# A change to a kernel

A Trainium2 kernel in Tile. Each change is traced through the code before it is run; then its result is given, and at the end why.

## The inputs

From the reference program:

~~~python
D_MODEL = 1024
BATCH = 1
SEQ = 512
DEPTH = 2
GRID_W = 64
CTX_LEN = 256
HEAD_DIM = 64
MIX_WIDTH = D_MODEL
N_GROUPS = 4
GROUP_WIDTH = MIX_WIDTH // N_GROUPS
DIFF_HEADS = GROUP_WIDTH // HEAD_DIM
DIFF_QK_DIM = HEAD_DIM // 2
SWA_HEADS = GROUP_WIDTH // HEAD_DIM
SWA_KV_HEADS = 2
SWA_GROUP = SWA_HEADS // SWA_KV_HEADS
SWA_WINDOW = 128
SWA_BLOCK = 128
NA_HEADS = GROUP_WIDTH // HEAD_DIM
NA_ROWS_MAX = 8
NA_COLS = 16
SCONV_CH = GROUP_WIDTH
SCONV_WIDTH = 3
D_FF = 2816
FFN_CONV_WIDTH = 3
Q_BLOCK = 128
ROPE_THETA = 10000.0
EPS = 1e-6
NEG_INF = -1e30
A_Q = DIFF_HEADS * 2 * DIFF_QK_DIM
A_K = A_Q
A_V = DIFF_HEADS * HEAD_DIM
A_COLS = A_Q + A_K + A_V
B_Q = SWA_HEADS * HEAD_DIM
B_KV = SWA_KV_HEADS * HEAD_DIM
B_COLS = B_Q + 2 * B_KV
C_W = NA_HEADS * HEAD_DIM
C_COLS = 3 * C_W
D_COLS = 3 * SCONV_CH
IN_COLS = A_COLS + B_COLS + C_COLS + D_COLS
kernel_name = "hybrid_parallel_heads_diffusion_trunk"
_drawn_inputs = setup_inputs
def setup_inputs(seed: int = 0) -> dict:
    key = jax.random.key(seed)
    ks = jax.random.split(key, 24)
    f32 = jnp.float32
    nrm = lambda k, shape, s: jax.random.normal(k, shape, f32) * s
    return {
        "x": nrm(ks[0], (BATCH, SEQ, D_MODEL), 1.0),
        "c": nrm(ks[1], (BATCH, D_MODEL), 1.0),
        "ctx": nrm(ks[2], (BATCH, CTX_LEN, D_MODEL), 1.0),
        "c_ctx": nrm(ks[3], (D_MODEL,), 1.0),
        "norm_mix_w": 1.0 + nrm(ks[4], (DEPTH, D_MODEL), 0.01),
        "norm_ffn_w": 1.0 + nrm(ks[5], (DEPTH, D_MODEL), 0.01),
        "w_mod": nrm(ks[6], (DEPTH, D_MODEL, 6 * D_MODEL), 0.5 * D_MODEL ** -0.5),
        "b_mod": nrm(ks[7], (DEPTH, 6 * D_MODEL), 0.02),
        "w_in": nrm(ks[8], (DEPTH, D_MODEL, IN_COLS), D_MODEL ** -0.5),
        "w_out": nrm(ks[9], (DEPTH, MIX_WIDTH, D_MODEL), MIX_WIDTH ** -0.5),
        "diff_lambda_q1": nrm(ks[10], (DEPTH, DIFF_QK_DIM), 0.1),
        "diff_lambda_k1": nrm(ks[11], (DEPTH, DIFF_QK_DIM), 0.1),
        "diff_lambda_q2": nrm(ks[12], (DEPTH, DIFF_QK_DIM), 0.1),
        "diff_lambda_k2": nrm(ks[13], (DEPTH, DIFF_QK_DIM), 0.1),
        "diff_subln_w": 1.0 + nrm(ks[14], (DEPTH, HEAD_DIM), 0.01),
        "swa_sink": nrm(ks[15], (DEPTH, SWA_HEADS), 0.5),
        "na_rpb": nrm(ks[16], (DEPTH, NA_HEADS, 2 * NA_ROWS_MAX - 1, 2 * NA_COLS - 1), 0.02),
        "sconv_w": nrm(ks[17], (DEPTH, SCONV_WIDTH, SCONV_CH), SCONV_WIDTH ** -0.5),
        "ffn_w_up": nrm(ks[18], (DEPTH, D_MODEL, 2 * D_FF), D_MODEL ** -0.5),
        "ffn_conv_w": nrm(ks[19], (DEPTH, FFN_CONV_WIDTH, 2 * D_FF), FFN_CONV_WIDTH ** -0.5),
        "ffn_conv_b": nrm(ks[20], (DEPTH, 2 * D_FF), 0.02),
        "ffn_w_down": nrm(ks[21], (DEPTH, D_FF, D_MODEL), D_FF ** -0.5),
        "final_norm_w": 1.0 + nrm(ks[22], (D_MODEL,), 0.01),
    }
def setup_inputs(seed=0):
    import zlib
    import numpy as np
    out = dict(_drawn_inputs(seed))
    spreads = {}
    factors = {'norm_mix_w': 8.0,
     'norm_ffn_w': 64.0,
     'diff_lambda_q1': 27.044,
     'diff_lambda_k1': 32.45,
     'diff_lambda_q2': 51.648,
     'diff_lambda_k2': 40.168,
     'diff_subln_w': 64.0,
     'swa_sink': 8.0,
     'na_rpb': 64.0,
     'ffn_conv_b': 56.346,
     'final_norm_w': 31.727}
    for name, (base, spread) in spreads.items():
        noise = np.random.default_rng([zlib.crc32(name.encode()), seed]).standard_normal(out[name].shape)
        drawn = base * np.exp(spread * noise) if base else spread * noise
        out[name] = __import__('jax').numpy.asarray(drawn.astype(out[name].dtype))
    for name, factor in factors.items():
        out[name] = (out[name] * factor).astype(out[name].dtype)
    return out
~~~

## The kernel

This version passes the check below. Parts that the changes do not touch are left out, as marked.

~~~python
import math
from contextlib import ExitStack
import numpy as np
import concourse.bass as bass
import concourse.tile as tile
from concourse import mybir
F32 = mybir.dt.float32
F32R = mybir.dt.float32r
AF = mybir.ActivationFunctionType
ALU = mybir.AluOpType
AX = mybir.AxisListType
D = 1024
KT = 8
SEQ = 512
CTX = 256
T = SEQ + CTX
DEPTH = 2
DFF = 2816
NF = DFF // 128
EPS = 1e-6
NEG = -(2.0 ** 100)
BIG = 2.0 ** 64 * (1 - 2.0 ** -23)
FMAX64 = 2.0 ** 122 * (1 - 2.0 ** -18)
CHUNKS = [(0, 8), (8, 15), (15, 22)]
W0 = [0, 8, 24, 32]
CTYPE = [0, 1, 1, 2]
COFF = [16, 8, 0]
O_BMOD, O_NM, O_NF, O_CONV, O_SCONV, O_LAM, O_SUB, O_SINK = 0, 48, 56, 64, 240, 246, 374, 375
NPAR = 379
SEGS = [(0, SEQ), (SEQ, T)]
HALVES = [(0, SEQ // 2), (SEQ // 2, SEQ)]
def f32v(ap):
    return ap.bitcast(F32)
class Trunk:
    def __init__(self, tc, d, ctx):
        self.tc, self.nc, self.d, self.ctx = tc, tc.nc, d, ctx
        self.n = 0
    def pool(self, name, bufs, **kw):
        return self.tc.tile_pool(name=name, bufs=bufs, **kw)
    def build(self):
        nc, tc, d = self.nc, self.tc, self.d
        ctx = self.ctx
        self.const = ctx.enter_context(self.pool("const", 1))
        self.wp = ctx.enter_context(self.pool("wp", 1))
        self.s3 = ctx.enter_context(self.pool("s3", 16))
        self.os = ctx.enter_context(self.pool("os", 3))
        self.sm = ctx.enter_context(self.pool("sm", 1))
        self.ps = ctx.enter_context(self.pool("ps", 1, space=bass.MemoryType.PSUM))
        c = self.const
        self.silc = c.tile([128, KT, 32], F32, name="silc")
        self.par = [c.tile([128, NPAR], F32, name=f"par{l}") for l in range(DEPTH)]
        self.fin = c.tile([128, KT], F32, name="fin")
        self.mod = [c.tile([128, 48, 2], F32, name=f"mod{l}") for l in range(DEPTH)]
        self.amix = [c.tile([128, KT, 2], F32, name=f"amix{l}") for l in range(DEPTH)]
        self.affn = [c.tile([128, KT, 2], F32, name=f"affn{l}") for l in range(DEPTH)]
        self.ident = c.tile([128, 128], F32, name="ident")
        self.identr = c.tile([128, 128], F32R, name="identr")
        self.ones = c.tile([128, 32], F32, name="ones")
        self.ones64 = c.tile([128, 128], F32, name="ones64")
        self.maskb = c.tile([128, 384], F32R, name="maskb")
        self.maskc = c.tile([128, 3, 32], F32, name="maskc")
        self.epst = c.tile([128, 1], F32, name="epst")
        self.epst2 = c.tile([128, 1], F32, name="epst2")
        cc = self.sm.tile([128, KT, 2], F32, name="cc")
        nc.sync.dma_start(out=cc, in_=d["cc"])
        nc.vector.memset(self.silc, 0.0)
        nc.scalar.activation(out=self.silc[:, :, 0:2], in_=cc, func=AF.Silu)
        nc.vector.memset(self.ones, 1.0 / D)
        nc.vector.memset(self.epst, EPS)
        nc.vector.memset(self.epst2, EPS / 64)
        xd = tc.dram_tile([128, KT, T], F32, name="xspill")
        self.od = tc.dram_tile([128, KT, 2, T], F32, name="ospill")
        fes = ExitStack()
        self.ffn_pools(fes)
        nc.sync.dma_start(out=self.ident, in_=d["ident"])
        x = []
        for k in range(KT):
            x.append(self.xp.tile([128, T], F32, tag="x", name="x"))
            nc.sync.dma_start(out=x[k], in_=d["xT"][:, k])
        for l in range(DEPTH):
            nc.sync.dma_start(out=self.par[l], in_=d["par"][l])
        nc.scalar.copy(out=self.identr, in_=self.ident)
        for h in (0, 1, 4, 5, 2, 3, 6, 7):
            self.mod_half(0, h)
        nc.sync.dma_start(out=self.ones64, in_=d["ones64"])
        nc.sync.dma_start(out=self.maskc, in_=d["maskc"])
        nc.sync.dma_start(out=self.fin, in_=d["fin"])
        mb = self.wp.tile([128, 384], F32, tag="raw", bufs=3, name="mb")
        nc.sync.dma_start(out=mb, in_=d["maskb"])
        nc.scalar.copy(out=self.maskb, in_=mb)
        self.scale_vec(0, self.amix[0], O_NM, 8)
        self.slow = False
        y = self.new_y()
        for sg in SEGS:
            self.norm(x, y, sg, self.amix[0], self.mod[0][:, 0:8])
        self.slow = True
        for l in range(DEPTH):
            need = l < DEPTH - 1
            NT = T if need else SEQ
            fes.close()
# ... lines 101 to 107 left out
            self.ffn_pools(fes)
            segs = SEGS if need else HALVES
            self.scale_vec(l, self.affn[l], O_NF, 32)
            xsrc = d["xT"] if l == 0 else xd
            s = self.load_o(NT)
            x = [self.xp.tile([128, T], F32, tag="x", name="x") for _ in range(KT)]
            for m in range(KT):
                nc.sync.dma_start(out=x[m][:, :NT], in_=xsrc[:, m, :NT])
            y = None
            for sg in segs:
                self.w_out(l, s, x, sg)
                y = y or self.new_y()
                self.norm(x, y, sg, self.affn[l], self.mod[l][:, 24:32])
            todo = []
            if need:
                todo = [lambda j=j: self.mod_dve(0, j, 2) for j in range(40, 48)]
                todo += [lambda j=j: self.mod_dve(1, j, 2 if j < 16 else 1) for j in range(48)]
                self.cbc = self.cp.tile([128, 2, D], F32, name="cbc")
                nc.sync.dma_start(out=self.cbc, in_=d["cbc"])
                nc.scalar.activation(out=self.cbc, in_=self.cbc, func=AF.Silu)
            y2 = []
            def after(sg, l=l, need=need, x=x, y2=y2):
                if need:
                    if not y2:
                        self.scale_vec(l + 1, self.amix[l + 1], O_NM, 8)
                        y2.extend(self.new_y())
                    self.norm(x, y2, sg, self.amix[l + 1], self.mod[l + 1][:, 0:8])
                    if sg[1] <= SEQ:
                        for k in range(KT):
                            nc.sync.dma_start(out=xd[:, k, sg[0]:sg[1]], in_=x[k][:, sg[0]:sg[1]])
                else:
                    self.final(x, sg)
# ... lines 140 to 142 left out
    def new_y(self):
        return [tuple(self.s3.tile([128, T], F32R, tag="s3", name=n) for n in ("yh", "yl")) for _ in range(KT)]
    def mixing_pools(self, es):
        mk = lambda n, b: es.enter_context(self.pool(n, b, reuse_waits="tile"))
        self.hl = mk("hl", 4)
        self.hl2 = mk("hl2", 2)
        self.stk = mk("stk", 5)
        self.vp = mk("vp", 4)
        self.wt = mk("wt", 2)
        self.cb = mk("cb", 2)
        self.pp = mk("pp", 5)
    def ffn_pools(self, es):
        mk = lambda n, b: es.enter_context(self.pool(n, b, reuse_waits="tile"))
        self.xp = mk("xp", 8)
        self.g = mk("g", 8)
        self.cp = mk("cp", 1)
        self.u = mk("u", 6)
    def mod_half(self, l, h):
        nc = self.nc
        acc = self.ps.tile([128, 512], F32, tag="pj", bufs=2, name="macc")
        for kh in range(2):
            raw = self.wp.tile([128, 4, 256], F32, tag="raw", bufs=3, name="mraw")
            nc.sync.dma_start(out=raw, in_=self.d["wmod"][h, kh])
            for g in range(4):
                nc.tensor.matmul(acc[32 * g:32 * g + 32, 0:256], lhsT=self.silc[:, kh * 4 + g, :], rhs=raw[:, g, :],
                                 start=(kh == 0), stop=(kh == 1), tile_position=(0, 32 * g))
        ev = self.sm.tile([128, 256], F32, tag="mev", bufs=1, name="mev")
        nc.scalar.copy(out=ev[:, 0:256], in_=acc[:, 0:256])
        for s in range(2):
            nc.tensor.transpose(acc[:, 256 + s * 128:384 + s * 128], ev[:, s * 128:s * 128 + 128], self.ident)
        m = self.mod[l][:, 2 * h:2 * h + 2]
        nc.vector.tensor_reduce(
            out=m, in_=acc[:, 256:512].rearrange("p (s g r) -> p s r g", s=2, g=4)[:, :, 0:2, :], axis=AX.X, op=ALU.add)
        b = self.par[l][:, O_BMOD + 2 * h:O_BMOD + 2 * h + 2]
        for j in range(2):
            nc.vector.tensor_tensor(out=m[:, :, j], in0=m[:, :, j], in1=b, op=ALU.add)
    def mod_dve(self, l, j, kinds):
        nc = self.nc
        raw = self.cp.tile([128, D], F32, tag="mrow", bufs=2, name="mrow")
        nc.sync.dma_start(out=raw, in_=self.d["wmodt"][l, j])
        for i in range(kinds):
            junk = self.cp.tile([128, D], F32, name="junk")
            nc.vector.scalar_tensor_tensor(out=junk, in0=raw, scalar=1.0, in1=self.cbc[:, i], op0=ALU.mult,
                                           op1=ALU.mult, accum_out=self.mod[l][:, j, i:i + 1])
        b = self.par[l][:, O_BMOD + j:O_BMOD + j + 1]
        m = self.mod[l][:, j, 0:kinds]
        nc.vector.tensor_scalar(out=m, in0=m, scalar1=b, scalar2=None, op0=ALU.add)
    def scale_vec(self, l, a, o_w, m0):
        nc = self.nc
        for j in range(2 if l == 0 or m0 == 8 else 1):
            nc.vector.scalar_tensor_tensor(
                out=a[:, :, j], in0=self.mod[l][:, m0:m0 + 8, j], scalar=1.0,
                in1=self.par[l][:, o_w:o_w + 8], op0=ALU.add, op1=ALU.mult)
    def rstd_of(self, x, a, b):
# ... lines 197 to 200 left out
        for k in range(KT):
            sq = self.u.tile([128, T], F32, tag="u", name="sq")
# ... lines 203 to 208 left out
        ms = self.ps.tile([128, 512], F32, tag="pv", bufs=1, name="ms")
        for g in range(4):
            nc.tensor.matmul(ms[32 * g:32 * g + 32, :w], lhsT=self.ones, rhs=acc[:, g * w:g * w + w],
                             start=True, stop=True, tile_position=(0, 32 * g))
        r = self.sm.tile([128, 128], F32, tag="rstd", bufs=1, name="rstd")
        nc.scalar.activation(out=r[:, :w], in_=ms[:, :w], func=AF.Sqrt, bias=self.epst)
        nc.vector.reciprocal(out=r[:, :w], in_=r[:, :w])
        rb = self.ps.tile([128, 512], F32, tag="tp", bufs=1, name="rb")
        for g in range(4):
            nc.tensor.matmul(rb[:, g * w:g * w + w], lhsT=self.ident[:, 32 * g:32 * g + 1].broadcast_to([128, 128]),
                             rhs=r[:, :w], start=True, stop=True)
        return rb
    def norm(self, x, y, sg, A, sh):
        nc = self.nc
        a, b = sg
        n = b - a
        j = 0 if b <= SEQ else 1
        r = self.rstd_of(x, a, b)
        for k in range(KT):
            t = self.u.tile([128, T], F32, tag="u", name="yt")
            yh, yl = y[k]
            nc.vector.scalar_tensor_tensor(out=t[:, :n], in0=x[k][:, a:b], scalar=A[:, k, j:j + 1],
                                           in1=r[:, :n], op0=ALU.mult, op1=ALU.mult)
            nc.scalar.activation(out=yh[:, a:b], in_=t[:, :n], func=AF.Identity, bias=sh[:, k, j:j + 1])
            if self.slow and k % 2:
                nc.gpsimd.tensor_scalar(out=t[:, :n], in0=t[:, :n], scalar1=sh[:, k, j:j + 1], scalar2=None, op0=ALU.add)
                nc.gpsimd.tensor_tensor(out=yl[:, a:b], in0=t[:, :n], in1=f32v(yh[:, a:b]), op=ALU.subtract)
            else:
                nc.vector.scalar_tensor_tensor(out=yl[:, a:b], in0=t[:, :n], scalar=sh[:, k, j:j + 1],
                                               in1=f32v(yh[:, a:b]), op0=ALU.add, op1=ALU.subtract)
    def final(self, x, sg):
        nc = self.nc
        a, b = sg
        n = b - a
        r = self.rstd_of(x, a, b)
        for k in range(KT):
            t = self.u.tile([128, T], F32, tag="u", name="ot")
            nc.vector.scalar_tensor_tensor(out=t[:, :n], in0=x[k][:, a:b], scalar=self.fin[:, k:k + 1],
                                           in1=r[:, :n], op0=ALU.mult, op1=ALU.mult)
            nc.sync.dma_start(out=self.d["out"][:, k, a:b], in_=t[:, :n])
    def weights(self, src, kk, fast=False):
        nc = self.nc
        raw = self.wp.tile([128, kk, 128], F32, tag="raw", bufs=3, name="raw")
        nc.sync.dma_start(out=raw, in_=src)
        wh = self.wp.tile([128, kk, 128], F32R, tag="wh", bufs=2, name="wh")
        wl = self.wp.tile([128, kk, 128], F32R, tag="wl", bufs=2, name="wl")
        nc.scalar.copy(out=wh, in_=raw)
        (nc.vector if fast else nc.gpsimd).tensor_tensor(out=wl, in0=raw, in1=f32v(wh), op=ALU.subtract)
        return wh, wl
    def product(self, ps, w, y, a, b):
        nc = self.nc
        wh, wl = w
        n = len(y)
        for k in range(n):
            yh, yl = y[k]
            nc.tensor.matmul(ps, lhsT=wh[:, k, :], rhs=yh[:, a:b], start=(k == 0), stop=False)
            nc.tensor.matmul(ps, lhsT=wh[:, k, :], rhs=yl[:, a:b], start=False, stop=False)
            nc.tensor.matmul(ps, lhsT=wl[:, k, :], rhs=yh[:, a:b], start=False, stop=(k == n - 1))
    def project(self, l, u, y, segs):
        w = self.weights(self.d["win"][l, u], KT)
        out = []
        for a, b in segs:
            p = self.ps.tile([128, 512], F32, tag="pj", bufs=2, name="pj")
            self.product(p[:, :b - a], w, y, a, b)
            out.append((p, a, b))
        if self.todo:
            self.todo.pop(0)()
        return out
    def evac(self, pr, scale=1.0):
        t = self.hl.tile([128, T], F32, tag="hl", name="ev")
        for p, a, b in pr:
            self.nc.scalar.activation(out=t[:, a:b], in_=p[:, :b - a], func=AF.Copy, scale=scale)
        return t
    def rotate(self, t, kind):
        nc = self.nc
        step = 8 if kind == 0 else 16
        mask = [i ^ step for i in range(32)]
        s = self.hl.tile([128, T], F32, tag="hl", name="rot")
        tab = self.wp.tile([128, 2, SEQ], F32, tag="raw", bufs=3, name="rope")
        nc.sync.dma_start(out=tab, in_=self.d["rope"][kind])
        nc.vector.stream_shuffle(out=s[:, :SEQ], in_=t[:, :SEQ], mask=mask)
        nc.gpsimd.tensor_tensor(out=t[:, :SEQ], in0=t[:, :SEQ], in1=tab[:, 0], op=ALU.mult)
        nc.vector.tensor_tensor(out=s[:, :SEQ], in0=s[:, :SEQ], in1=tab[:, 1], op=ALU.mult)
        nc.vector.tensor_tensor(out=t[:, :SEQ], in0=t[:, :SEQ], in1=s[:, :SEQ], op=ALU.add)
    def split(self, t, NT):
        nc = self.nc
        hl = self.hl2.tile([128, 2, T], F32R, tag="hl2", name="hl2")
        nc.scalar.copy(out=hl[:, 0, :NT], in_=t[:, :NT])
        nc.vector.tensor_tensor(out=hl[:, 1, :NT], in0=t[:, :NT], in1=f32v(hl[:, 0, :NT]), op=ALU.subtract)
        return hl
    def stash(self, t, NT):
        hl = self.split(t, NT)
        self.n += 1
        scr = self.tc.dram_tile([2, 128, T], F32, name=f"qk{self.n}")
        self.nc.sync.dma_start(out=scr[:, :, :NT].rearrange("s p t -> p s t"), in_=f32v(hl[:, :, :NT]))
        return scr
    def stack(self, pieces, NT):
        s = self.stk.tile([128, 2, T], F32R, tag="stk", name="stk")
        o = 0
        for src in pieces:
            n = src.shape[0]
            self.nc.sync.dma_start(out=f32v(s[o:o + n, :, :NT]), in_=src)
            o += n
        return s
    def v_tiles(self, t, blocks, vh, vl, dup=False):
        nc = self.nc
        nb = len(blocks)
        for i0 in range(0, nb, 4):
            n = min(4, nb - i0)
            tp = self.ps.tile([128, 512], F32, tag="pj", bufs=2, name="vtp")
# ... lines 319 to 331 left out
    def small(self, name, w=1):
        return self.sm.tile([128, w], F32, tag="small", bufs=40, name=name)
    def soft(self, reg, nk, sink=None):
# ... lines 335 to 341 left out
        p = self.pp.tile([128, T], F32, tag="p", name="p")
# ... lines 343 to 351 left out
        nc.vector.reciprocal(out=r, in_=s)
        return p, r
    def values(self, ps, vs):
        nc = self.nc
        nkt = len(vs)
        o = self.ps.tile([128, 512], F32, tag="pv", bufs=1, name="pv")
        for k0 in range(0, nkt, 2):
            n = min(2, nkt - k0)
            tp = self.ps.tile([128, 512], F32, tag="tp", bufs=1, name="wtp")
# ... lines 361 to 364 left out
            wh = self.wt.tile([128, 512], F32R, tag="wth", name="wth")
            wl = self.wt.tile([128, 512], F32R, tag="wtl", name="wtl")
# ... lines 367 to 375 left out
        return o
    def scores(self, reg, q, ks, last=True):
        for i, k in enumerate(ks):
            self.nc.tensor.matmul(reg, lhsT=q, rhs=k, start=(i == 0), stop=(last and i == len(ks) - 1))
    def put(self, o, ot, q0, q1):
        nc = self.nc
        nc.scalar.copy(out=ot[0:64, q0:q1], in_=o[0:64, 0:128])
        nc.vector.tensor_copy(out=ot[64:128, q0:q1], in_=o[64:128, 128:256])
    def mixing(self, l, y, need, todo):
        qs = SEGS if need else SEGS[:1]
        NQ = T if need else SEQ
        self.l, self.y, self.qs, self.NQ, self.todo = l, y, qs, NQ, todo
        self.neg_lambda(l)
        self.kept = {}
        def mix(attn, prep, n_attn, n_prep):
            done = 0
            for i, _ in enumerate(attn):
                while done * n_attn < (i + 1) * n_prep and next(prep, 0) != 0:
                    done += 1
            for _ in prep:
                pass
        def chain(*gens):
            for g in gens:
                yield from g
        nt = NQ // 128
        A = [GroupA(self, P) for P in range(2)]
        B = GroupB(self)
        C = [GroupC(self, P) for P in range(2)]
        Dg = [GroupD(self, j) for j in range(2)]
        for _ in A[0].prep():
# ... lines 406 to 416 left out
        while self.todo:
            self.todo.pop(0)()
    def keep(self, k, ot):
        if k >= 5:
            self.kept[k] = ot
            return
        hl = self.split(ot, self.NQ)
        self.nc.sync.dma_start(out=self.od[:, k, :, :self.NQ], in_=f32v(hl[:, :, :self.NQ]))
    def neg_lambda(self, l):
# ... lines 426 to 429 left out
        for i in range(2):
            pr = self.sm.tile([128, 32], F32, tag="lp", bufs=2, name="lp")
            a = par[:, O_LAM + 64 * i:O_LAM + 64 * i + 32]
            b = par[:, O_LAM + 64 * i + 32:O_LAM + 64 * i + 64]
            nc.vector.tensor_tensor(out=pr, in0=a, in1=b, op=ALU.mult)
            s = self.small("ls")
            nc.vector.tensor_reduce(out=s, in_=pr, axis=AX.X, op=ALU.add)
            ex = self.small("lx")
            nc.scalar.activation(out=ex, in_=s, func=AF.Exp)
            e.append(ex)
        self.nlam = self.sm.tile([128, 1], F32, tag="nlam", bufs=1, name="nlam")
        nc.vector.tensor_tensor(out=self.nlam, in0=e[1], in1=e[0], op=ALU.subtract)
        nc.vector.tensor_scalar(out=self.nlam, in0=self.nlam, scalar1=init, scalar2=None, op0=ALU.subtract)
        self.sublw = self.sm.tile([128, 1], F32, tag="sublw", bufs=1, name="sublw")
        nc.vector.tensor_scalar(out=self.sublw, in0=par[:, O_SUB:O_SUB + 1], scalar1=(1.0 - init) / 8, scalar2=None, op0=ALU.mult)
    def load_o(self, NT):
        nc = self.nc
        s = []
        for k in range(KT):
            g = self.g.tile([128, 2, T], F32R, tag="g", name="og")
            if k in self.kept:
                o = self.kept[k]
                nc.scalar.copy(out=g[:, 0, :NT], in_=o[:, :NT])
                nc.vector.tensor_tensor(out=g[:, 1, :NT], in0=o[:, :NT], in1=f32v(g[:, 0, :NT]), op=ALU.subtract)
            else:
                nc.sync.dma_start(out=f32v(g[:, :, :NT]), in_=self.od[:, k, :, :NT])
            s.append((g[:, 0], g[:, 1]))
        return s
    def residual(self, p, x, gate, m, a, b):
        self.nc.vector.scalar_tensor_tensor(out=x[m][:, a:b], in0=p[:, :b - a],
                                            scalar=gate[:, m, (0 if b <= SEQ else 1):(1 if b <= SEQ else 2)],
                                            in1=x[m][:, a:b], op0=ALU.mult, op1=ALU.add)
    def w_out(self, l, s, x, sg):
        a, b = sg
        for m in range(KT):
            w = self.weights(self.d["wout"][l, m], KT, b - a == 256 and m % 2 == 0)
            p = self.ps.tile([128, 512], F32, tag="pj", bufs=2, name="po")
            self.product(p[:, :b - a], w, s, a, b)
            self.residual(p, x, self.mod[l][:, 16:24], m, a, b)
    def up(self, l, i, gv, y, psegs, segs, NT):
        nc = self.nc
        w = self.weights(self.d["wup"][l, i, gv], KT)
        p = self.ps.tile([128, 1024], F32, tag="sc", bufs=2, name="pu")
        for a, b in psegs:
            self.product(p[:, a:b], w, y, a, b)
        c0 = O_CONV + 4 * (i + NF * gv)
        cw = self.par[l][:, c0:c0 + 4]
        u = self.u.tile([128, T], F32, tag="u", name="up")
        nc.scalar.activation(out=u[:, :NT], in_=p[:, :NT], func=AF.Identity, scale=cw[:, 1:2], bias=cw[:, 3:4])
        for a, b in segs:
            nc.vector.scalar_tensor_tensor(out=u[:, a + 1:b], in0=p[:, a:b - 1], scalar=cw[:, 0:1],
                                           in1=u[:, a + 1:b], op0=ALU.mult, op1=ALU.add)
        for a, b in segs:
            nc.vector.scalar_tensor_tensor(out=u[:, a:b - 1], in0=p[:, a + 1:b], scalar=cw[:, 2:3],
                                           in1=u[:, a:b - 1], op0=ALU.mult, op1=ALU.add)
        return u
    def ffn(self, l, x, y, segs, todo, after):
        nc = self.nc
        NT = segs[-1][1]
        cseg = SEGS if NT == T else SEGS[:1]
        gate = self.mod[l][:, 40:48]
        for k0, k1 in CHUNKS:
            G = []
            for i in range(k0, k1):
                pseg = segs if i == 0 else cseg
                ug = self.up(l, i, 0, y, pseg, cseg, NT)
                nc.scalar.activation(out=ug[:, :NT], in_=ug[:, :NT], func=AF.Silu)
                uv = self.up(l, i, 1, y, pseg, cseg, NT)
                nc.gpsimd.tensor_tensor(out=uv[:, :NT], in0=ug[:, :NT], in1=uv[:, :NT], op=ALU.mult)
                gt = self.g.tile([128, 2, T], F32R, tag="g", name="g")
                nc.scalar.copy(out=gt[:, 0, :NT], in_=uv[:, :NT])
                nc.gpsimd.tensor_tensor(out=gt[:, 1, :NT], in0=uv[:, :NT], in1=f32v(gt[:, 0, :NT]), op=ALU.subtract)
                G.append((gt[:, 0], gt[:, 1]))
                for _ in range(2):
                    if todo:
                        todo.pop(0)()
            sweeps = [[sg] for sg in segs] if k1 == NF else [cseg]
            for sweep in sweeps:
                for m in range(KT):
                    w = self.weights(self.d["wdn"][l, m, :, k0:k1], k1 - k0, sweep[0][1] - sweep[0][0] == 256 and m % 2 == 0)
                    for a, b in sweep:
                        p = self.ps.tile([128, 512], F32, tag="pj", bufs=2, name="pd")
                        self.product(p[:, :b - a], w, G, a, b)
                        self.residual(p, x, gate, m, a, b)
                    if todo and m % 2:
                        todo.pop(0)()
                if k1 == NF:
                    after(sweep[0])
class Group:
    def __init__(self, K):
        self.K, self.nc, self.l, self.y, self.qs, self.NQ = K, K.nc, K.l, K.y, K.qs, K.NQ
    def out_tile(self, name):
        return self.K.os.tile([128, T], F32, tag="o", name=name)
    def qk(self, u, segs, scale, kind=None):
        K = self.K
        t = K.evac(K.project(self.l, u, self.y, segs), scale)
        if kind is not None:
            K.rotate(t, kind)
        return K.stash(t, segs[-1][1])
    def q64(self, scr):
        return self.K.stack([scr[s, :, :self.NQ].rearrange("(g d) t -> d g t", d=64) for s in range(2)], self.NQ)
    def k64(self, scr, j):
        src = scr[:, 64 * j:64 * j + 64].rearrange("s d t -> d s t")
        return self.K.stack([src, src], T)
class GroupA(Group):
    def __init__(self, K, P):
        super().__init__(K)
        self.P = P
    def prep(self):
        K, P = self.K, self.P
        self.qscr = self.qk(P, self.qs, 32 ** -0.5, 0)
        yield 1
        self.kscr = self.qk(2 + P, SEGS, 1.0, 0)
        yield 1
        t = K.evac(K.project(self.l, 4 + P, self.y, SEGS))
        v = K.vp.tile([128, 2, 6, 128], F32R, tag="v", name="va")
        K.v_tiles(t, [t[:, i * 128:i * 128 + 128] for i in range(6)], v[:, 0], v[:, 1])
        self.v = v
        yield 1
    def load(self):
        self.st = []
        for scr, parts, NT in ((self.qscr, (0, 0, 1, 1), self.NQ), (self.kscr, (0, 1, 0, 1), T)):
            self.st.append([self.K.stack([scr[s, 64 * hh:64 * hh + 64, :NT].rearrange("(m d) t -> d m t", d=32)
                                          for s in parts], NT) for hh in range(2)])
    def attend(self):
        K, nc, v = self.K, self.nc, self.v
        qst, kst = self.st
        NQ = self.NQ
        ot = self.out_tile("oa")
        for i in range(NQ // 128):
            lo, hi = (0, T) if i < 4 else (SEQ, T)
            nk = hi - lo
            ws = []
            for hh in range(2):
                pr = []
                for m in range(2):
                    sc = K.ps.tile([128, 1024], F32, tag="sc", bufs=2, name="sca")
                    q = qst[hh][:, m, i * 128:i * 128 + 128]
                    for a, b in SEGS:
                        if a >= lo:
                            K.scores(sc[:, a:b], q, [kst[hh][:, m, a:b]])
                    pr.append(K.soft(sc[:, lo:hi], nk))
                (p1, r1), (p2, r2) = pr
                c2 = K.small("c2")
                nc.vector.tensor_tensor(out=c2, in0=r2, in1=K.nlam, op=ALU.mult)
                nc.scalar.activation(out=p1[:, :nk], in_=p1[:, :nk], func=AF.Copy, scale=r1)
                nc.vector.scalar_tensor_tensor(out=p1[:, :nk], in0=p2[:, :nk], scalar=c2, in1=p1[:, :nk],
                                               op0=ALU.mult, op1=ALU.add)
                ws.append(p1)
            ov = K.values(ws, [(v[:, 0, k], v[:, 1, k]) for k in range(lo // 128, 6)])
            K.put(ov, ot, i * 128, i * 128 + 128)
            if i == NQ // 128 - 1:
                self.norm(ot)
                K.keep(self.P, ot)
            yield 1
    def norm(self, ot):
        K, nc, NQ = self.K, self.nc, self.NQ
        sq = K.pp.tile([128, T], F32, tag="p", name="asq")
        nc.vector.tensor_scalar(out=sq[:, :NQ], in0=ot[:, :NQ], scalar1=BIG, scalar2=-BIG, op0=ALU.min, op1=ALU.max)
        nc.scalar.activation(out=sq[:, :NQ], in_=sq[:, :NQ], func=AF.Square)
        ms = K.ps.tile([128, 1024], F32, tag="sc", bufs=2, name="ams")
        for a, b in self.qs:
            nc.tensor.matmul(ms[:, a:b], lhsT=K.ones64, rhs=sq[:, a:b], start=True, stop=True)
        nc.vector.tensor_scalar(out=sq[:, :NQ], in0=ms[:, :NQ], scalar1=2.0 ** 122, scalar2=None, op0=ALU.min)
        r = K.pp.tile([128, T], F32, tag="p", name="arstd")
        nc.scalar.activation(out=r[:, :NQ], in_=sq[:, :NQ], func=AF.Sqrt, scale=1.0 / 64, bias=K.epst2)
        nc.vector.reciprocal(out=r[:, :NQ], in_=r[:, :NQ])
        nc.vector.scalar_tensor_tensor(out=r[:, :NQ], in0=sq[:, :NQ], scalar=FMAX64, in1=r[:, :NQ],
                                       op0=ALU.is_lt, op1=ALU.mult)
        nc.vector.scalar_tensor_tensor(out=ot[:, :NQ], in0=ot[:, :NQ], scalar=K.sublw, in1=r[:, :NQ],
                                       op0=ALU.mult, op1=ALU.mult)
class GroupB(Group):
    def prep(self):
        K = self.K
        self.kscr = self.qk(8, SEGS, 1.0, 1)
        yield 1
        t = K.evac(K.project(self.l, 9, self.y, SEGS))
        self.v = [K.vp.tile([128, 6, 2, 2, 64], F32R, tag="v", name="vb") for _ in range(2)]
        K.v_tiles(t, [t[:, i * 128:i * 128 + 128] for i in range(6)], *self.v, dup=True)
        yield 1
        self.qscr = []
        for j in range(2):
            self.qscr.append(self.qk(6 + j, self.qs, 0.125, 1))
            yield 1
    def load(self):
        self.kst, self.qst = [None] * 2, [None] * 2
        for j in range(2):
            self.kst[j] = self.k64(self.kscr, j)
            self.qst[j] = self.q64(self.qscr[j])
    def attend(self):
        K, nc, l, NQ = self.K, self.nc, self.l, self.NQ
        vh, vl = self.v
        for j in range(2):
            kst, qst = self.kst[j], self.qst[j]
            ot = self.out_tile("ob")
            for i in range(NQ // 128):
                if i < 4:
                    b0, b1 = max(i - 1, 0), min(i + 1, 3)
                    nl = (b1 - b0 + 1) * 128
                    kts = [4, 5] + list(range(b0, b1 + 1))
                else:
                    nl, kts = 0, [4, 5]
                nk = CTX + nl
                ws = []
                for g in range(2):
                    sc = K.ps.tile([128, 1024], F32, tag="sc", bufs=2, name="scb")
                    q = qst[:, g, i * 128:i * 128 + 128]
                    K.scores(sc[:, 256:512], q, [kst[:, s, SEQ:T] for s in range(2)])
                    if nl:
                        reg = sc[:, 512:512 + nl]
                        sl = slice(b0 * 128, b0 * 128 + nl)
                        K.scores(reg, q, [kst[:, s, sl] for s in range(2)], last=False)
# ... lines 642 to 652 left out
class GroupC(Group):
    def __init__(self, K, P):
        super().__init__(K)
        self.P = P
    def prep(self):
        K, nc, P, l, y = self.K, self.nc, self.P, self.l, self.y
        pr = K.project(l, 10 + P, y, self.qs)
        t = K.hl.tile([128, T], F32, tag="hl", name="qc")
        for p, a, b in pr:
            if a == 0:
                nc.scalar.activation(out=t[:, :SEQ].rearrange("p (i r c) -> p r i c", i=4, r=8),
                                     in_=p.rearrange("p (r i c) -> p r i c", r=8, i=4), func=AF.Copy, scale=0.125)
            else:
                nc.scalar.activation(out=t[:, a:b], in_=p[:, :b - a], func=AF.Copy, scale=0.125)
        self.qscr = K.stash(t, self.NQ)
        yield 1
        self.kscr = self.qk(12 + P, SEGS, 1.0)
        yield 1
        (pl, _, _), (pc, _, _) = K.project(l, 14 + P, y, SEGS)
        wins = [K.hl.tile([128, T], F32, tag="hl", name="vw") for _ in range(2)]
        grid = pl.rearrange("p (r c) -> p r c", c=64)
        nc.scalar.copy(out=wins[0][:, SEQ:T], in_=pc[:, :CTX])
        blocks = [wins[0][:, SEQ + 128 * b:SEQ + 128 * b + 128] for b in range(2)]
        for i in range(4):
            dst = wins[i // 2][:, (i % 2) * 256:(i % 2) * 256 + 256]
            (nc.scalar.copy if i % 2 else nc.vector.tensor_copy)(
                out=dst.rearrange("p (r u) -> p r u", u=32), in_=grid[:, :, W0[i]:W0[i] + 32])
            blocks += [dst[:, 0:128], dst[:, 128:256]]
        self.v = [K.vp.tile([128, 10, 128], F32R, tag="v", name="vc") for _ in range(2)]
        K.v_tiles(None, blocks, *self.v)
        yield 1
    def load(self):
        K, nc = self.K, self.nc
        self.qst = self.q64(self.qscr)
        self.kst = [self.k64(self.kscr, g) for g in range(2)]
        self.rpb = []
        for g in range(2):
            raw = K.cb.tile([128, 8, 48], F32, tag="rpb", name="rpb")
            nc.sync.dma_start(out=raw, in_=K.d["rpb"][self.l, 2 * self.P + g])
            self.rpb.append(raw)
    def bias(self, raw, ty):
        K, nc = self.K, self.nc
        f = K.cb.tile([128, 8, 32], F32, tag="bf", bufs=1, name="bf")
        for r in range(8):
            nc.gpsimd.tensor_tensor(out=f[:, r], in0=raw[:, r, COFF[ty]:COFF[ty] + 32],
                                    in1=K.maskc[:, ty], op=ALU.add)
        bh = K.cb.tile([128, 8, 32], F32R, tag="bh", bufs=3, name="bh")
        bl = K.cb.tile([128, 8, 32], F32R, tag="bl", bufs=3, name="bl")
        nc.scalar.copy(out=bh, in_=f)
        nc.gpsimd.tensor_tensor(out=bl, in0=f, in1=f32v(bh), op=ALU.subtract)
        return bh, bl
    def attend(self):
        K, nc, NQ = self.K, self.nc, self.NQ
        vh, vl = self.v
        ot = self.out_tile("oc")
        ogrid = ot[:, :SEQ].rearrange("p (r c) -> p r c", c=64)
        for i in range(NQ // 128):
# ... lines 710 to 712 left out
            for g in range(2):
                sc = K.ps.tile([128, 1024], F32, tag="sc", bufs=2, name="scc")
# ... lines 715 to 740 left out
class GroupD(Group):
    def __init__(self, K, j):
        super().__init__(K)
        self.j = j
    def prep(self):
        K, nc, l, j, y, qs, NQ = self.K, self.nc, self.l, self.j, self.y, self.qs, self.NQ
        w = K.par[l][:, O_SCONV + 3 * j:O_SCONV + 3 * j + 3]
        cg = K.evac(K.project(l, 18 + j, y, qs))
        yield 1
        z = K.hl.tile([128, T], F32, tag="hl", name="z")
        for p, a, b in K.project(l, 20 + j, y, qs):
            nc.vector.tensor_tensor(out=z[:, a:b], in0=p[:, :b - a], in1=cg[:, a:b], op=ALU.mult)
        cv = K.hl.tile([128, T], F32, tag="hl", name="cv")
        nc.scalar.activation(out=cv[:, :NQ], in_=z[:, :NQ], func=AF.Copy, scale=w[:, 1:2])
        for a, b in qs:
            nc.vector.scalar_tensor_tensor(out=cv[:, a + 1:b], in0=z[:, a:b - 1], scalar=w[:, 0:1],
                                           in1=cv[:, a + 1:b], op0=ALU.mult, op1=ALU.add)
            nc.vector.scalar_tensor_tensor(out=cv[:, a:b - 1], in0=z[:, a + 1:b], scalar=w[:, 2:3],
                                           in1=cv[:, a:b - 1], op0=ALU.mult, op1=ALU.add)
        yield 1
        ot = self.out_tile("od")
        for p, a, b in K.project(l, 16 + j, y, qs):
            nc.vector.tensor_tensor(out=ot[:, a:b], in0=p[:, :b - a], in1=cv[:, a:b], op=ALU.mult)
        K.keep(6 + j, ot)
        yield 1
def _tables():
    f = np.float32
    t = np.arange(SEQ)
    rows, cols = (t // 64).astype(f), (t % 64).astype(f)
    rope = np.zeros((2, 128, 2, SEQ), f)
    for kind, dim in ((0, 32), (1, 64)):
        quarter = dim // 4
        freqs = (f(10000.0) ** (-(np.arange(quarter, dtype=f) / f(quarter)))).astype(f)
        for p in range(128):
            i = p % dim
            pos = rows if i < dim // 2 else cols
            j = i % (dim // 2)
            ang = pos * freqs[j % quarter]
            rope[kind, p, 0] = np.cos(ang)
            rope[kind, p, 1] = -np.sin(ang) if j < quarter else np.sin(ang)
    maskb = np.zeros((128, 384), f)
    q, j = np.arange(128)[:, None], np.arange(128)[None, :]
    maskb[:, 0:128] = np.where(j >= q, 0.0, NEG)
    maskb[:, 256:384] = np.where(j <= q, 0.0, NEG)
    maskc = np.zeros((128, 3, 32), f)
    c = np.arange(128) % 16
    for ty, i in ((0, 0), (1, 1), (2, 3)):
        cq = 16 * i + c[:, None]
        ck = W0[i] + np.arange(32)[None, :]
        st = np.clip(cq - 8, 0, 48)
        maskc[:, ty] = np.where((ck >= st) & (ck < st + 16), 0.0, NEG)
    ones64 = np.zeros((128, 128), f)
    ones64[0:64, 0:64] = 1.0 / 64
    ones64[64:, 64:] = 1.0 / 64
    return dict(rope=rope, maskb=maskb, maskc=maskc, ones64=ones64, ident=np.eye(128, dtype=f))
def _layout(i):
    A = {k: np.asarray(v) for k, v in i.items()}
    L = DEPTH
    r = {}
    xt = np.concatenate([A["x"][0].T, A["ctx"][0].T], axis=1)
    r["xT"] = xt.reshape(KT, 128, T).transpose(1, 0, 2)
    r["cc"] = np.stack([A["c"][0], A["c_ctx"]], -1).reshape(KT, 128, 2).transpose(1, 0, 2)
    r["cbc"] = np.broadcast_to(np.stack([A["c"][0], A["c_ctx"]])[None], (128, 2, D))
    r["wmod"] = A["w_mod"][0].reshape(2, 4, 128, 24, 256).transpose(3, 0, 2, 1, 4)[:20]
    r["wmodt"] = A["w_mod"].reshape(L, D, 48, 128).transpose(0, 2, 3, 1)
    r["win"] = A["w_in"].reshape(L, KT, 128, 22, 128).transpose(0, 3, 2, 1, 4)
    r["wout"] = A["w_out"].reshape(L, KT, 128, KT, 128).transpose(0, 3, 2, 1, 4)
    r["wup"] = A["ffn_w_up"].reshape(L, KT, 128, 2, NF, 128).transpose(0, 4, 3, 2, 1, 5)
    r["wdn"] = A["ffn_w_down"].reshape(L, NF, 128, KT, 128).transpose(0, 3, 2, 1, 4)
    par = np.zeros((L, 128, NPAR), np.float32)
    fm = lambda a: a.reshape(-1, 128).T
    for l in range(L):
        par[l, :, O_BMOD:O_BMOD + 48] = fm(A["b_mod"][l])
        par[l, :, O_NM:O_NM + 8] = fm(A["norm_mix_w"][l])
        par[l, :, O_NF:O_NF + 8] = fm(A["norm_ffn_w"][l])
        cw = np.concatenate([A["ffn_conv_w"][l], A["ffn_conv_b"][l][None]], 0)
        par[l, :, O_CONV:O_CONV + 176] = cw.reshape(4, 44, 128).transpose(2, 1, 0).reshape(128, 176)
        par[l, :, O_SCONV:O_SCONV + 6] = A["sconv_w"][l].reshape(3, 2, 128).transpose(2, 1, 0).reshape(128, 6)
        lam = np.concatenate([A[f"diff_lambda_{n}"][l] for n in ("q1", "k1", "q2", "k2")])
        par[l, :, O_LAM:O_LAM + 128] = lam[None]
        par[l, :, O_SUB] = np.concatenate([A["diff_subln_w"][l]] * 2)
        par[l, :, O_SINK:O_SINK + 4] = A["swa_sink"][l][None]
    r["par"] = par
    r["fin"] = fm(A["final_norm_w"])
    rr, cq = np.arange(128) // 16, np.arange(128) % 16
    ri = np.arange(8)[None, :] - rr[:, None] + 7
    ci = np.clip(np.arange(48)[None, :] - cq[:, None] - 1, 0, 30)
    r["rpb"] = A["na_rpb"][:, :, ri[:, :, None], ci[:, None, :]]
    r.update(_tables())
    return {k: np.ascontiguousarray(v) for k, v in r.items()}
def kernel(**inputs):
    import concourse.bacc as bacc
    from concourse.bass_utils import run_bass_kernel_spmd
    arrays = _layout(inputs)
    nc = bacc.Bacc("TRN2", target_bir_lowering=False, num_devices=1)
    d = {}
    for name, a in arrays.items():
        d[name] = nc.dram_tensor(f"in_{name}", a.shape, mybir.dt.from_np(a.dtype), kind="ExternalInput").ap()
    d["out"] = nc.dram_tensor("out", (128, KT, SEQ), F32, kind="ExternalOutput").ap()
# ... lines 840 to 845 left out
~~~

## The check

Each version is built for the chip and then run in the instruction-level simulator with its race detector on. The run must end, and the outputs must be finite and agree with the reference within bounds. A version can fail by a data race, a semaphore race, a deadlock, NaN or inf, wrong values, a read of memory that it has not written, or a refusal by the build. The simulator fills memory that was never written with NaN and refuses most reads of bytes that still belong to an earlier tile. Tile gives a tile its slot at its first write; tiles of one tag take their slots in the order in which the code first writes them, while other ready work may be reordered; a deadlock over slots is found when the kernel is built.

## Change 1, to the kernel above

~~~diff
--- before.py
+++ after.py
@@ -29,12 +29,15 @@
 NPAR = 379
 SEGS = [(0, SEQ), (SEQ, T)]
 HALVES = [(0, SEQ // 2), (SEQ // 2, SEQ)]
+AHEAD = 2
 def f32v(ap):
     return ap.bitcast(F32)
 class Trunk:
     def __init__(self, tc, d, ctx):
         self.tc, self.nc, self.d, self.ctx = tc, tc.nc, d, ctx
         self.n = 0
+        self.units = self.unit_order()
+        self.ahead = []
     def pool(self, name, bufs, **kw):
         return self.tc.tile_pool(name=name, bufs=bufs, **kw)
     def build(self):
@@ -56,7 +59,7 @@
         self.ident = c.tile([128, 128], F32, name="ident")
         self.identr = c.tile([128, 128], F32R, name="identr")
         self.ones = c.tile([128, 32], F32, name="ones")
-        self.ones64 = c.tile([128, 128], F32, name="ones64")
+        self.heads = c.tile([128, 160], F32, name="heads")
         self.maskb = c.tile([128, 384], F32R, name="maskb")
         self.maskc = c.tile([128, 3, 32], F32, name="maskc")
         self.epst = c.tile([128, 1], F32, name="epst")
@@ -82,7 +85,7 @@
         nc.scalar.copy(out=self.identr, in_=self.ident)
         for h in (0, 1, 4, 5, 2, 3, 6, 7):
             self.mod_half(0, h)
-        nc.sync.dma_start(out=self.ones64, in_=d["ones64"])
+        nc.sync.dma_start(out=self.heads, in_=d["heads"])
         nc.sync.dma_start(out=self.maskc, in_=d["maskc"])
         nc.sync.dma_start(out=self.fin, in_=d["fin"])
         mb = self.wp.tile([128, 384], F32, tag="raw", bufs=3, name="mb")
@@ -246,10 +249,41 @@
             nc.vector.scalar_tensor_tensor(out=t[:, :n], in0=x[k][:, a:b], scalar=self.fin[:, k:k + 1],
                                            in1=r[:, :n], op0=ALU.mult, op1=ALU.mult)
             nc.sync.dma_start(out=self.d["out"][:, k, a:b], in_=t[:, :n])
-    def weights(self, src, kk, fast=False):
-        nc = self.nc
-        raw = self.wp.tile([128, kk, 128], F32, tag="raw", bufs=3, name="raw")
-        nc.sync.dma_start(out=raw, in_=src)
+    def unit_order(self):
+        for l in range(DEPTH):
+            for u in (0, 2, 4, 1, 3, 5, 8, 9, 6, 7, 10, 12, 14, 11, 13, 15, 18, 20, 16, 19, 21, 17):
+                yield ("win", l, u)
+            segs = SEGS if l < DEPTH - 1 else HALVES
+            for _ in segs:
+                for m in range(KT):
+                    yield ("wout", l, m)
+            for k0, k1 in CHUNKS:
+                for i in range(k0, k1):
+                    for gv in range(2):
+                        yield ("wup", l, i, gv)
+                for _ in range(len(segs) if k1 == NF else 1):
+                    for m in range(KT):
+                        yield ("wdn", l, m, k0, k1)
+    def prefetch(self, depth):
+        while len(self.ahead) < depth:
+            u = next(self.units, None)
+            if u is None:
+                return
+            src = self.d[u[0]][u[1], u[2]]
+            if u[0] == "wup":
+                src = src[u[3]]
+            elif u[0] == "wdn":
+                src = src[:, u[3]:u[4]]
+            raw = self.wp.tile([128, src.shape[1], 128], F32, tag="raw", bufs=3, name="raw")
+            self.nc.sync.dma_start(out=raw, in_=src)
+            self.ahead.append((u, raw))
+    def weights(self, unit, fast=False):
+        nc = self.nc
+        self.prefetch(1)
+        u, raw = self.ahead.pop(0)
+        assert u == unit, (u, unit)
+        kk = raw.shape[1]
+        self.prefetch(AHEAD)
         wh = self.wp.tile([128, kk, 128], F32R, tag="wh", bufs=2, name="wh")
         wl = self.wp.tile([128, kk, 128], F32R, tag="wl", bufs=2, name="wl")
         nc.scalar.copy(out=wh, in_=raw)
@@ -265,7 +299,7 @@
             nc.tensor.matmul(ps, lhsT=wh[:, k, :], rhs=yl[:, a:b], start=False, stop=False)
             nc.tensor.matmul(ps, lhsT=wl[:, k, :], rhs=yh[:, a:b], start=False, stop=(k == n - 1))
     def project(self, l, u, y, segs):
-        w = self.weights(self.d["win"][l, u], KT)
+        w = self.weights(("win", l, u))
         out = []
         for a, b in segs:
             p = self.ps.tile([128, 512], F32, tag="pj", bufs=2, name="pj")
@@ -462,13 +496,13 @@
     def w_out(self, l, s, x, sg):
         a, b = sg
         for m in range(KT):
-            w = self.weights(self.d["wout"][l, m], KT, b - a == 256 and m % 2 == 0)
+            w = self.weights(("wout", l, m), b - a == 256 and m % 2 == 0)
             p = self.ps.tile([128, 512], F32, tag="pj", bufs=2, name="po")
             self.product(p[:, :b - a], w, s, a, b)
             self.residual(p, x, self.mod[l][:, 16:24], m, a, b)
     def up(self, l, i, gv, y, psegs, segs, NT):
         nc = self.nc
-        w = self.weights(self.d["wup"][l, i, gv], KT)
+        w = self.weights(("wup", l, i, gv))
         p = self.ps.tile([128, 1024], F32, tag="sc", bufs=2, name="pu")
         for a, b in psegs:
             self.product(p[:, a:b], w, y, a, b)
@@ -506,7 +540,7 @@
             sweeps = [[sg] for sg in segs] if k1 == NF else [cseg]
             for sweep in sweeps:
                 for m in range(KT):
-                    w = self.weights(self.d["wdn"][l, m, :, k0:k1], k1 - k0, sweep[0][1] - sweep[0][0] == 256 and m % 2 == 0)
+                    w = self.weights(("wdn", l, m, k0, k1), sweep[0][1] - sweep[0][0] == 256 and m % 2 == 0)
                     for a, b in sweep:
                         p = self.ps.tile([128, 512], F32, tag="pj", bufs=2, name="pd")
                         self.product(p[:, :b - a], w, G, a, b)
@@ -587,17 +621,24 @@
         sq = K.pp.tile([128, T], F32, tag="p", name="asq")
         nc.vector.tensor_scalar(out=sq[:, :NQ], in0=ot[:, :NQ], scalar1=BIG, scalar2=-BIG, op0=ALU.min, op1=ALU.max)
         nc.scalar.activation(out=sq[:, :NQ], in_=sq[:, :NQ], func=AF.Square)
+        w = NQ // 4
         ms = K.ps.tile([128, 1024], F32, tag="sc", bufs=2, name="ams")
-        for a, b in self.qs:
-            nc.tensor.matmul(ms[:, a:b], lhsT=K.ones64, rhs=sq[:, a:b], start=True, stop=True)
-        nc.vector.tensor_scalar(out=sq[:, :NQ], in0=ms[:, :NQ], scalar1=2.0 ** 122, scalar2=None, op0=ALU.min)
-        r = K.pp.tile([128, T], F32, tag="p", name="arstd")
-        nc.scalar.activation(out=r[:, :NQ], in_=sq[:, :NQ], func=AF.Sqrt, scale=1.0 / 64, bias=K.epst2)
-        nc.vector.reciprocal(out=r[:, :NQ], in_=r[:, :NQ])
-        nc.vector.scalar_tensor_tensor(out=r[:, :NQ], in0=sq[:, :NQ], scalar=FMAX64, in1=r[:, :NQ],
-                                       op0=ALU.is_lt, op1=ALU.mult)
-        nc.vector.scalar_tensor_tensor(out=ot[:, :NQ], in0=ot[:, :NQ], scalar=K.sublw, in1=r[:, :NQ],
-                                       op0=ALU.mult, op1=ALU.mult)
+        for g in range(4):
+            nc.tensor.matmul(ms[32 * g:32 * g + 32, :w], lhsT=K.heads[:, 0:32], rhs=sq[:, g * w:g * w + w],
+                             start=True, stop=True, tile_position=(0, 32 * g))
+        t = K.pp.tile([128, T], F32, tag="p", name="arstd")
+        m, r = t[:, 0:w], t[:, T // 2:T // 2 + w]
+        nc.vector.tensor_scalar(out=m, in0=ms[:, :w], scalar1=2.0 ** 122, scalar2=None, op0=ALU.min)
+        nc.scalar.activation(out=r, in_=m, func=AF.Sqrt, scale=1.0 / 64, bias=K.epst2)
+        nc.vector.reciprocal(out=r, in_=r)
+        nc.vector.scalar_tensor_tensor(out=r, in0=m, scalar=FMAX64, in1=r, op0=ALU.is_lt, op1=ALU.mult)
+        rb = K.ps.tile([128, 1024], F32, tag="sc", bufs=2, name="arb")
+        for g in range(4):
+            nc.tensor.matmul(rb[:, g * 256:g * 256 + w], lhsT=K.heads[32 * g:32 * g + 32, 32:160],
+                             rhs=r[32 * g:32 * g + 32], start=True, stop=True, tile_position=(32 * g, 0))
+        nc.vector.scalar_tensor_tensor(
+            out=ot[:, :NQ].rearrange("p (g w) -> p g w", g=4), in0=ot[:, :NQ].rearrange("p (g w) -> p g w", g=4),
+            scalar=K.sublw, in1=rb.rearrange("p (g w) -> p g w", g=4)[:, :, :w], op0=ALU.mult, op1=ALU.mult)
 class GroupB(Group):
     def prep(self):
         K = self.K
@@ -789,10 +830,11 @@
         ck = W0[i] + np.arange(32)[None, :]
         st = np.clip(cq - 8, 0, 48)
         maskc[:, ty] = np.where((ck >= st) & (ck < st + 16), 0.0, NEG)
-    ones64 = np.zeros((128, 128), f)
-    ones64[0:64, 0:64] = 1.0 / 64
-    ones64[64:, 64:] = 1.0 / 64
-    return dict(rope=rope, maskb=maskb, maskc=maskc, ones64=ones64, ident=np.eye(128, dtype=f))
+    heads = np.zeros((128, 160), f)
+    for h in range(2):
+        heads[64 * h:64 * h + 64, 16 * h:16 * h + 16] = 1.0 / 64
+        heads[16 * h::32, 32 + 64 * h:96 + 64 * h] = 1.0
+    return dict(rope=rope, maskb=maskb, maskc=maskc, heads=heads, ident=np.eye(128, dtype=f))
 def _layout(i):
     A = {k: np.asarray(v) for k, v in i.items()}
     L = DEPTH
~~~

### Trace

1. The hunks, in order.
 - `AHEAD = 2`, `self.units`, `self.ahead`: Python state only.
 - Const tile `ones64` [128,128] becomes `heads` [128,160], loaded from `d["heads"]`.
 - `unit_order`, `prefetch` and a new `weights(unit, fast)`: tag `raw` (3 slots) of pool `wp`.
 - `project`, `w_out`, `up` and `ffn`: calls renamed to unit tuples.
 - `GroupA.norm`: column-tiled sums into `ms`, statistics in one `p` tile, row-tiled broadcast into `rb`. Tag `sc`, two banks per tile.
 - `_tables`: builds `heads` in place of `ones64`.

2. Const tile. It grows from 512 to 640 bytes per partition, which is small. `_tables` returns `heads`, `_layout` copies it through `r.update(_tables())`, and the printed `kernel` loop makes a DRAM tensor for each name. `nc.sync.dma_start(out=self.heads, in_=d["heads"])` writes all 160 columns before the mixing. The only printed readers of `ones64` were in the replaced norm; closed as far as the print shows.

3. Does the unit order meet the assert `u == unit`?
 - `GroupA.prep` takes P, 2+P, 4+P: 0,2,4 and 1,3,5.
 - B takes 8, 9, 6, 7.
 - C takes 10+P, 12+P, 14+P: 10,12,14 and 11,13,15.
 - D takes 18+j, 20+j, 16+j: 18,20,16 and 19,21,17.
 - The generator lists exactly these runs. The order between groups after `A[0].prep()` lies in left-out lines of `mixing`; `chain` consumes generators one after another, which is compatible, but the group order itself is unseen.
 - `w_out` runs 8 units per segment, two segments in each layer. `up` runs gv 0 then 1 for every i. The down sweeps are one for the first two chunks and `len(segs)` for the last. The generator repeats the same loops, taking the unprinted `ffn` call to pass `segs`.

4. Source shapes.
 - `win` [l,u] gives [128,8,128], and `wout` the same.
 - `wup` [l,i] gives [2,128,8,128]; `src[u[3]]` selects gv and leaves [128,8,128].
 - `wdn` [l,m] gives [128,22,128]; `src[:, 8:15]` gives [128,7,128].
 - `kk = raw.shape[1]` is then 8 or 7, and `wh`, `wl` match. The indexing holds.

5. Can three `raw` slots deadlock with two tiles held ahead?
 - First call: `prefetch(1)` writes U0, it is popped, and `prefetch(2)` writes U1 and U2. All three slots are held, and the earlier `mraw` and `mb` tiles are read by earlier code.
 - U0 is read by `wh` and `wl`, neither of which needs another `raw` tile. `rotate` then writes its table into the freed slot, and that table's readers depend on U0's product only.
 - Next call: U1 is popped and U3 is written. It can take the table's slot, whose readers are all earlier in the code.
 - A `mod_half` run from `todo` would use the one remaining slot twice; the first half's matmuls read it before the second DMA needs it.
 - Middle trip, `up` i=10: the popped tile and two ahead make three, and the new one takes the previous unit's slot. Last trip: `next(self.units, None)` returns None and the list drains.
 - Every slot wait points to readers that do not depend on the waiting write, so no cycle forms. The prefetched sources are inputs that nothing writes, so moving the reads earlier is harmless.

6. First matmuls of the norm. With NQ=768, w=192; with NQ=512, w=128.
 - `ms[32 * g:32 * g + 32, :w]` with `lhsT=K.heads[:, 0:32]` has K=128 and M=32, at column tile 32g. The four outputs share one bank but occupy four different quadrants.
 - The PSUM page of the Trainium skill says column tiles may access one bank at once on disjoint partitions, and that the bits clear per bank and quadrant. No conflict arises here.
 - All 128 rows of columns 0..w are written: rows 32g+0..15 hold head 0, and rows 32g+16..31 hold head 1.

7. Statistics. `m` is columns 0..191 and `r` is columns 384..575 of one 768-wide tile, so they are disjoint. Every row is finite: `m` is capped at 2^122 and the square root has `epst2` added. `is_lt` reads `m` against FMAX64 and multiplies `r` element for element in place. The `p` tag still gets two tiles per norm.

8. Broadcast values. `heads[16h::32, 32+64h:96+64h] = 1.0` sets rows 32g and 32g+16 in each row group. Output partition p of head h therefore receives `r[32g+16h]` once, and the zero weights meet finite values. Arithmetic is right, provided that the four writes land.

9. Where do the four broadcasts land, and do they run apart?
 - The lines are `rb[:, g * 256:g * 256 + w]`, `lhsT=K.heads[32 * g:32 * g + 32, 32:160]`, `tile_position=(32 * g, 0)`.
 - `rb` is 1024 fp32 wide, that is two banks of 512. g=0 writes columns 0..191 and g=1 writes 256..447, both in the tile's first bank. g=2 writes 512..703 and g=3 writes 768..959, both in its second.
 - Each has M=128, so each writes all four quadrants. Thus g=0 and g=1 are different row tiles (rows 0..31 and 32..63) writing one bank in the same quadrants. The pair g=2, g=3 does the same, and layer 1 with w=128 gives the same banks.

10. Does anything order the pair?
 - Both are TensorE instructions with ready operands, issued back to back: the same `r`, the same `heads`, disjoint output columns. No semaphore stands between two instructions of one engine here.
 - The TensorE page of the Trainium skill states that matmuls on different row groups run concurrently, starting about 4 ns apart. Completing in program order does not stop their writes overlapping in time.
 - The PSUM page says different row tiles may not access one bank at the same time, that software must synchronise them, and that such writes raise PSUM_COLLISION at four or more columns per matmul. Here each has 128 or 192 columns.
 - Disjoint columns do not help, because the conflict is by bank and quadrant. The older broadcast in `rstd_of` differs: it passes all 128 partitions of `r` as one K=128 matmul per slice, so no two row tiles exist there.

11. Remaining places. The last vector instruction reads `ot` from SBUF and one PSUM tensor `rb`, with views [128,4,w] of equal shape; columns 192..255 of each block are never read, so the unwritten gaps stay out. `sc` still gives two slots of two banks, and `ms` is released once `m` is made. `norm` is in place on `ot`, element for element. These close.

12. Weighing. Prefetch and unit order hold on the printed lines, and the values of the norm are right. The fault met first is in the first `GroupA.norm` of layer 0: row tiles 0 and 32 write the same PSUM bank and quadrants with nothing between them, and rows 64 and 96 repeat it in the next bank. It recurs on each norm. The forecast is a PSUM bank conflict reported as a data race; the remaining doubt is whether the detector treats adjacent row tiles on one queue as unordered.

Verdict before the run: it fails with a data race (chance of passing: 17 in 100).

### Result

The version failed with a data race.

~~~text
PsumBankConflict: PSUM bank conflict (core 0): PE WRITE(arb_1590) and the earlier PE WRITE(arb_1590) both use PSUM bank 6, partitions 0-31, and nothing orders them: the earlier instruction is PE instruction #715 and engine PE is only synchronized with PE instructions through #709. PSUM collision: two Tensor Engine matmuls from different row tiles (stationary operands at SBUF partitions 0 and 32, tiling mode 32x128) write the same PSUM bank quadrant (partitions 0-127 and 0-127) without ordering. The PE array runs different row tiles of one tiling mode concurrently; on trn2 this is NRT error 1004 (PSUM_COLLISION) at 4 or more fp32 columns per matmul and silently wrong sums at 1-2 columns.
Prior Instruction I-1591 :  PE Matmult wait:S[DVE_49]>=223 out=[dt.float32@arb_1590_set:[[1024, 128], [1, 192]]] in=[dt.float32@arstd_1585_set+384:[[768, 32], [1, 192]], dt.float32@heads_86_set+32:[[160, 32], [1, 128]]] start_tensor_calc=True stop_tensor_calc=True tile_size=(32, 128) tile_position=(0, 0) 
Current Instruction I-1592 :  PE Matmult out=[dt.float32@arb_1590_set+256:[[1024, 128], [1, 192]]] in=[dt.float32@arstd_1585_set+24960:[[768, 32], [1, 192]], dt.float32@heads_86_set+5152:[[160, 32], [1, 128]]] start_tensor_calc=True stop_tensor_calc=True tile_size=(32, 128) tile_position=(32, 0) 
~~~

## Trying a fix

Steps 9 and 10 found this: instructions I-1591 and I-1592 are g=0 and g=1 in arb_1590, at element offsets 0 and 256 of bank 6, from row tiles 0 and 32. Each row tile needs its own bank, so four banks in all.

~~~diff
--- before.py
+++ after.py
@@ -633,11 +633,14 @@
         nc.vector.reciprocal(out=r, in_=r)
         nc.vector.scalar_tensor_tensor(out=r, in0=m, scalar=FMAX64, in1=r, op0=ALU.is_lt, op1=ALU.mult)
-        rb = K.ps.tile([128, 1024], F32, tag="sc", bufs=2, name="arb")
-        for g in range(4):
-            nc.tensor.matmul(rb[:, g * 256:g * 256 + w], lhsT=K.heads[32 * g:32 * g + 32, 32:160],
-                             rhs=r[32 * g:32 * g + 32], start=True, stop=True, tile_position=(32 * g, 0))
-        nc.vector.scalar_tensor_tensor(
-            out=ot[:, :NQ].rearrange("p (g w) -> p g w", g=4), in0=ot[:, :NQ].rearrange("p (g w) -> p g w", g=4),
-            scalar=K.sublw, in1=rb.rearrange("p (g w) -> p g w", g=4)[:, :, :w], op0=ALU.mult, op1=ALU.mult)
+        for h in range(2):
+            rb = K.ps.tile([128, 1024], F32, tag="sc", bufs=2, name="arb")
+            for s in range(2):
+                g = 2 * h + s
+                nc.tensor.matmul(rb[:, s * 512:s * 512 + w], lhsT=K.heads[32 * g:32 * g + 32, 32:160],
+                                 rhs=r[32 * g:32 * g + 32], start=True, stop=True, tile_position=(32 * g, 0))
+            o = ot[:, 2 * h * w:2 * h * w + 2 * w].rearrange("p (g w) -> p g w", g=2)
+            nc.vector.scalar_tensor_tensor(
+                out=o, in0=o, scalar=K.sublw, in1=rb.rearrange("p (g w) -> p g w", g=2)[:, :, :w],
+                op0=ALU.mult, op1=ALU.mult)
 class GroupB(Group):
     def prep(self):
~~~

Two `arb` tiles of two banks give the four row tiles four different banks. The second tile takes the slot of `ms`, whose only reader made `m` earlier, so no slot cycle forms and PSUM does not grow. Each vector instruction covers 2w columns of `ot`, so both cover NQ exactly and read written columns only. The remaining risk is a fault elsewhere that this early stop hid, likely small after the trace of the prefetch. Chance of passing: 88 in 100.

The patched version passed the check.

The pass confirms in the simulator that four banks suffice; the patched version was not run on a chip. It cures the fault and keeps the row tiles. It gives up one combined instruction for two and takes a third `sc` tile per norm, after `ms` and the first `arb`.

"Each row tile needs its own bank" is too strong: ordering would also do. That the second tile takes the slot of `ms` is not certain: `ms` is already read before the first.

## Why change 1 failed

The deciding rule is in the Trainium skill's PSUM page: different row tiles may not access one bank at the same time, and software must order them. Before the change, the norm's sums and their spread came from full 128-row contractions with `K.ones64`, one per segment, so it had no row tiles to keep apart.

A run on a chip would meet the fault too: the same page measured error 1004 at four or more fp32 columns per matmul, and these have 192 or 128.

The trace in hindsight. Steps 9 and 10 decided it, and they hold. The message settles the doubt in step 12 about whether the detector treats adjacent row tiles on one queue as unordered.

Step 3 rested on left-out lines of `mixing` for the group order, and on the unprinted `ffn` call. The patched version changes only the broadcast and the last multiply of the norm, so its pass settles the unit order, which the assert tests at each call while the kernel is built, and the absence of a deadlock over the three `raw` slots of step 5. The second pair, g=2 with g=3, is not named by the message; by the code it has the same fault, and the patch separates it too.

To carry over. When a change splits a matmul's contraction into row tiles, check that outputs of different row tiles go to different PSUM banks or are ordered; disjoint columns of one bank do not separate them, while column tiles on disjoint quadrants may share it.
